# A change to a kernel

A Trainium2 kernel in raw Bass. Each change is traced through the code before it is run; then its result is given, and at the end why.

## The inputs

From the reference program:

~~~python
D_MODEL = 1024
BATCH = 1
SEQ = 512
DEPTH = 1
DSA_PATTERNS = ((128, 1), (512, 4), (2048, 16))
DSA_GROUPS = 3
DSA_HEADS = 8
DSA_HEAD_DIM = 64
DSA_WIDTH = DSA_HEADS * DSA_HEAD_DIM
DSA_BLOCK = 128
ROPE_THETA = 10000.0
GDN_HEADS = 8
GDN_KEY_DIM = 64
GDN_VAL_DIM = 64
GDN_K_WIDTH = GDN_HEADS * GDN_KEY_DIM
GDN_V_WIDTH = GDN_HEADS * GDN_VAL_DIM
GDN_CONV = 4
GDN_CHUNK = 64
NORM_EPS = 1e-6
IN_SIZES = (
    DSA_GROUPS * 3 * DSA_WIDTH,
    DSA_WIDTH,
    2 * GDN_K_WIDTH + GDN_V_WIDTH,
    GDN_V_WIDTH,
    GDN_HEADS,
    GDN_HEADS,
    D_MODEL,
    D_MODEL,
)
IN_WIDTH = sum(IN_SIZES)
GRID_W = 64
CTX_LEN = 256
HEAD_DIM = D_MODEL // 16
A_HEADS = 4
B_HEADS = 4
C_HEADS = 8
A_WIDTH = A_HEADS * HEAD_DIM
B_WIDTH = B_HEADS * HEAD_DIM
C_WIDTH = C_HEADS * HEAD_DIM
MIX_WIDTH = A_WIDTH + B_WIDTH + C_WIDTH
HGRN_CHUNK = 16
HGRN_F_FLOOR = 1e-20
RWKV_W_RANK = 64
RWKV_A_RANK = 64
RWKV_G_RANK = 128
RWKV_LN_EPS = 64e-5
NA_WIN_ROWS = 8
NA_WIN_COLS = 16
def setup_inputs(seed=0):
    out = dict(first_inputs(seed))
    for name, value in second_inputs(seed + 1).items():
        if name != "x":
            out[name + "_2"] = value
    return out
def setup_inputs(seed=0):
    import zlib
    import numpy as np
    out = dict(_drawn_inputs(seed))
    spreads = {}
    factors = {'gdn_norm_w': 3.034,
     'ctx_2': 13.748,
     'norm1_gain_2': 8.0,
     'norm2_gain_2': 37.808,
     'b_ada_2': 2.973,
     'hgrn_gn_gain_2': 64.0,
     'rwkv_w_up_2': 30.384,
     'rwkv_a0_2': 8.0,
     'rwkv_kk_scale_2': 200.0,
     'rwkv_k_a_2': 8.0,
     'rwkv_ln_gain_2': 200.0,
     'rwkv_ln_bias_2': 200.0,
     'na_q_gain_2': 64.0,
     'na_k_gain_2': 64.0,
     'na_rpb_2': 200.0,
     'b_router_group_2': 64.0,
     'b_router_expert_2': 64.0,
     'c_ctx_2': 6.438,
     'rwkv_w0_2': 8.0}
    for name, (base, spread) in spreads.items():
        noise = np.random.default_rng([zlib.crc32(name.encode()), seed]).standard_normal(out[name].shape)
        drawn = base * np.exp(spread * noise) if base else spread * noise
        out[name] = jnp.asarray(drawn.astype(out[name].dtype))
    for name, factor in factors.items():
        out[name] = (out[name] * factor).astype(out[name].dtype)
    return out
~~~

## The kernel

This version passes the check below. Parts that the changes do not touch are left out, as marked.

~~~python
import math
from contextlib import ExitStack
import numpy as np
import concourse.bass as bass
from concourse import mybir
F32 = mybir.dt.float32
ALU = mybir.AluOpType
ACT = mybir.ActivationFunctionType
AX = mybir.AxisListType
P = 128
S = 512
CTX = 256
T2 = CTX + S
D = 1024
KD = D // P
TT = S // P
# ... lines 17 to 19 left out
N_EXP = 32
# ... lines 21 to 23 left out
FT = D_EXP // P
# ... lines 25 to 34 left out
        self.eng, self.sem, self.n = eng, sem, 0
# ... lines 36 to 52 left out
        names = [n for n in self.sems if not n.startswith("soft")]
        self.handles = [nc.alloc_semaphore(f"{self.name}_{n}", num=mine + i) for i, n in enumerate(names)]
        s.sem = dict(zip(names, self.handles))
# ... lines 56 to 68 left out
    total = over or start + sum(share for share, prog in parts)
    spans, at = [], start
    for share, prog in parts:
# ... lines 72 to 91 left out
    total = sum(share for share, prog in parts)
    spans, at = [], 0.0
    for share, prog in parts:
# ... lines 95 to 110 left out
        self.before = [max((b for b in range(g) if self.slot[b] == self.slot[g]), default=None) for g in range(len(tiles))]
        self.nth = [self.slot[:g + 1].count(self.slot[g]) for g in range(len(tiles))]
        self.landed = [nc.alloc_semaphore(f"landed{i}") for i in range(self.N + 1)]
        self.used = nc.alloc_semaphore("used")
# ... lines 115 to 117 left out
    def tile(self, g):
        return self.extra if self.slot[g] == self.N else self.ring[:, self.slot[g]]
# ... lines 120 to 137 left out
class Pairs:
    SEMS = ["halved", "folded", "prod", "copied", "added"]
    def __init__(self, nc, K, at, source, folds, banks, plain=0, ready=None):
        self.nc, self.K, self.at, self.source, self.folds, self.banks, self.plain, self.ready = nc, K, at, source, folds, banks, plain, ready
# ... lines 142 to 148 left out
    def halve(eng, ns, sem, x, y, done=0):
        half = x.shape[1] // 2
# ... lines 151 to 189 left out
    def multiply(self, eng, sem, q, halved=(0, 0, 0, 0)):
# ... lines 191 to 193 left out
        half = kd // 2
        used = ws.used
# ... lines 196 to 208 left out
        folded, prod, copied, added = 4 * self.before(q), 5 * self.before(q), self.copies(q), 3 * self.before(q)
# ... lines 210 to 228 left out
            eng.wait_ge(sem["added"], added)
# ... lines 230 to 247 left out
        eng.wait_ge(sem["added"], added + 2)
# ... lines 249 to 258 left out
    def copy(self, eng, sem, q, i, raw, shape=None, unit=1):
# ... lines 260 to 265 left out
        to, ps = raw(tile)[:, cols.start // unit:cols.stop // unit], shape(ps) if shape else ps
        self.nc.scalar.activation(to, ps, ACT.Copy).then_inc(sem["copied"], 1)
    def add(self, eng, sem, q, i, raw, shape=None, unit=1):
        if q < self.plain:
            return
        ps, tile, cols = self.more(eng, sem, q, i)
        to, ps = raw(tile)[:, cols.start // unit:cols.stop // unit], shape(ps) if shape else ps
        self.nc.vector.tensor_tensor(to, ps, to, ALU.add).then_inc(sem["added"], 1)
# ... lines 274 to 285 left out
            eng.wait_ge(sem["added"], 3 * self.before(q) + 3 - i)
# ... lines 287 to 293 left out
        after = next(g, None)
# ... lines 295 to 322 left out
def projection(nc, K, h, tiles, banks, emptied=None, free=None, by_vector=False):
    n, first, ws = len(tiles), K.stream.take(len(tiles)), K.stream
    def place(t, out):
        bank, at, width = out[0], out[1], out[2]
# ... lines 327 to 376 left out
def feature_tile(to, ctx=True):
    outs = [(1, 0, CTX, part_of(0, CTX), True, to[:, 0:CTX].unsqueeze(1), CTX)] if ctx else []
    return Tile(outs + [(0, 0, S, part_of(CTX, S), True, to[:, -S:].unsqueeze(1), S)])
def token_tile(to, ctx=True):
# ... lines 381 to 397 left out
        for i, (to, of) in enumerate(pieces):
# ... lines 399 to 402 left out
        for to, of in ((cos, consts["cos1"]), (sin, consts["sin1"])):
# ... lines 404 to 406 left out
        for to, of in late:
            eng.dma_start(to, of).then_inc(sem["late"], 16)
        yield 1.0
        eng.wait_ge(sem["late"], 16 * len(late))
# ... lines 411 to 417 left out
                eng.wait_ge(sem["added"], k - 2)
            nc.scalar.activation(acc if k == 0 else square[:, k % 2], x[:, k], ACT.Square).then_inc(sem["squared"], 1)
        eng.wait_ge(sem["vecs"], 16)
        eng.wait_ge(sem["summed"], 1)
        nc.scalar.activation(rate, K.psum[:, sums], ACT.Ln, scale=1.0 / D, bias=K.eps).then_inc(sem["rooted"], 1)
        eng.wait_ge(sem["rooted"], 1)
        nc.scalar.activation(rate, rate, ACT.Exp, scale=-0.5).then_inc(sem["rooted"], 1)
# ... lines 425 to 427 left out
        eng.wait_ge(sem["added"], KD - 1)
        nc.tensor.matmul(K.psum[:, sums], K.ones, acc, start=True, stop=True).then_inc(sem["summed"], 1)
# ... lines 430 to 437 left out
                    eng.wait_ge(sem["added"], k - 1)
                nc.vector.tensor_tensor(acc, acc, square[:, k % 2], ALU.add).then_inc(sem["added"], 1)
# ... lines 440 to 453 left out
    nc.scalar.activation(rstd, rstd, ACT.Exp, scale=-0.5).then_inc(sem["rooted"], 1)
# ... lines 455 to 464 left out
                eng.wait_ge(sem["used"], k - 1)
            nc.scalar.activation(square[:, k % 2], ctx[:, k], ACT.Square).then_inc(sem["squared"], 1)
        yield 0.6
        eng.wait_ge(sem["used"], KD)
# ... lines 469 to 473 left out
            nc.tensor.matmul(K.psum[:, bank, :CTX], K.ones, square[:, k % 2], start=(k == 0), stop=(k == KD - 1)).then_inc(sem["used"], 1)
# ... lines 475 to 490 left out
        nc.scalar.activation(r1, r1, ACT.Exp, scale=-0.5).then_inc(sem["rooted"], 1)
        eng.wait_ge(sem["scaled"], 1)
        nc.scalar.activation(r12, r12, ACT.Ln, scale=1.0 / D, bias=K.eps).then_inc(sem["rooted"], 1)
        eng.wait_ge(sem["rooted"], 3)
        nc.scalar.activation(r12, r12, ACT.Exp, scale=-0.5).then_inc(sem["rooted"], 1)
# ... lines 496 to 516 left out
    bank = lambda g: (0, 2, 3, 5)[g % NB]
# ... lines 518 to 652 left out
                    m.then_inc(sem["summed"], 1)
# ... lines 654 to 666 left out
                    eng.wait_ge(sem["summed"], (TT - 1) * g + u + 1)
# ... lines 668 to 679 left out
    return Program(["summed", "emptied"] + two.SEMS, sync=ws.requests(first, n + nz), gpsimd=gpsimd, tensor=tensor, scalar=scalar, vector=vector)
# ... lines 681 to 686 left out
        for to, of in loads:
# ... lines 688 to 707 left out
def attention(nc, K, items, ready, s_sb, pt_sb, stat, take, sbanks, tbanks, mbank):
    pairs = [(items[i], items[i + 1]) for i in range(0, len(items), 2)]
# ... lines 710 to 843 left out
def dilated_attention(nc, K, sb, qk, v, window, causal, far, stat, gated):
# ... lines 845 to 852 left out
    with Stage(nc, "dsa", "scored", "masked", "lowered", "exped", "turned", "copied_act", "copied_dve", "mixed", "taken") as st:
        sem = st.sem
# ... lines 855 to 930 left out
        def _(act):
            act.preload_act_table_set(LOG_EXP)
            for u in range(n_units + 2):
# ... lines 934 to 941 left out
                if u >= 2 and u % 2 == 0:
# ... lines 943 to 945 left out
                    w, last = u - 2, keys(u - 2) * P
# ... lines 947 to 950 left out
def dilated_join(nc, K, z, order, far, stat, far_stat, gated, banks):
    low, den = stat[:, 0], stat[:, 1]
    cols = lambda x: x.rearrange("p t h -> p (t h)")
    def tensor(eng, sem):
        yield 0.0
        for t in range(TT):
            rows = slice(32 * t, 32 * t + 32)
# ... lines 958 to 964 left out
                eng.wait_ge(sem["weighed"], 1)
            if m >= 2:
                eng.wait_ge(sem["joined"], m - 1)
# ... lines 968 to 997 left out
        nc.vector.tensor_tensor(both, both, cols(den[:, 0]), ALU.mult).then_inc(sem["weighed"], 1)
# ... lines 999 to 1005 left out
                                    K.psum[:, banks[2 * (m % 2) + 1]].rearrange("p (i a) -> p i a", a=TT), ALU.mult).then_inc(sem["joined"], 1)
            eng.wait_ge(sem["joined"], m + 1)
# ... lines 1008 to 1016 left out
    K.stream.extra = sb("wring4", [P, KD * P])[:]
    K.gdn_gain = sb("gdn_gain", [P, S])
# ... lines 1019 to 1050 left out
    K.vecs2, K.rows2, K.reset = sb("vecs2", [P, N_VECS2]), sb("rows2", [P, 768]), sb("reset", [P, T2])
# ... lines 1052 to 1056 left out
    K.cond, K.b_ada, K.norm1, K.norm2 = take(16), take(48), take(8), take(8)
    K.hlb, K.mu, K.rw, K.na_gain, K.desc, K.eps_ln = take(8), take(9), take(18), take(2), take(8), take(1)
    K.count, K.one_row = take(SLOTS), take(N_EXP)
    K.mod, K.gains = sb("mod", [P, 48, 2]), sb("gains", [P, 3, KD])
def second_inputs(nc, K):
    K.far, K.inputs = ExitStack(), ExitStack()
    K.nqkv = [K.far.enter_context(nc.sbuf_tensor(n, shape, F32, side="right"))
              for n, shape in (("n_q", [P, 4, S]), ("n_k", [P, 4, T2]), ("n_v", [P, NCH, 512]))]
    K.h2 = K.inputs.enter_context(nc.sbuf_tensor("h2", [P, KD, T2], F32, side="right"))
# ... lines 1066 to 1100 left out
def merge_stage(nc, K, a, h, x1, spare, gatedB, merged):
    ph = ExitStack()
    def sb(name, shape):
        return ph.enter_context(nc.sbuf_tensor(name, shape, F32))
# ... lines 1105 to 1107 left out
    after = {}
# ... lines 1109 to 1116 left out
    with Stage(nc, "merge", "gated", "taken", "v", *two.SEMS, *[f"ada{j}" for j in range(ADA_SLOTS)],
               "vecs", "zero", "silud", "used", "adapted", "turned", "modded") as st:
        sem = st.sem
# ... lines 1120 to 1123 left out
                    sync.wait_ge(sem["used"], part - ADA_SLOTS + 1)
# ... lines 1125 to 1153 left out
                m.then_inc(sem["used"], 1)
# ... lines 1155 to 1188 left out
                        act.wait_ge(sem["used"], part + 1)
# ... lines 1190 to 1199 left out
        def _(dve):
# ... lines 1201 to 1211 left out
            for q in range(KD):
                for i in range(3):
                    two.add(dve, sem, q, i, raw(q))
                if q % 2:
                    for i in range(2):
                        up, x = raw(q)(i), 2 * (q // 2) + i
# ... lines 1218 to 1229 left out
def out_project(nc, K, src, x, gain, banks, sums, buffers, diffs, folds):
# ... lines 1231 to 1242 left out
        eng.wait_ge(sem["summed"], 2 * (KD - 2))
# ... lines 1244 to 1248 left out
    def vector(eng, sem):
        def total(t, which=(0, 1)):
            for i in which:
                eng.wait_ge(sem["squared"], 2 * t + i + 1)
                if t >= 2:
                    eng.wait_ge(sem["summed"], 2 * (t - 2) + i + 1)
                nc.vector.tensor_tensor(acc[:, i], acc[:, i], square[:, i], ALU.add).then_inc(sem["summed"], 1)
# ... lines 1256 to 1262 left out
            nc.vector.tensor_tensor(to, ps, to, ALU.add).then_inc(sem["added"], 1)
# ... lines 1264 to 1298 left out
                    eng.wait_ge(sem["summed"], 2 * (t - 2) + i + 1)
# ... lines 1300 to 1342 left out
def last_project(nc, K, a, wide, mix_r, x, gain, mixed, weights, pre, loads):
# ... lines 1344 to 1393 left out
        def add(t):
            eng.wait_ge(sem["squared"], t + 1)
            if t >= 2:
                eng.wait_ge(sem["added"], t - 1)
            nc.vector.tensor_tensor(acc, acc, K.tmp[:, t % 2], ALU.add).then_inc(sem["added"], 1)
# ... lines 1399 to 1407 left out
    def scalar(eng, sem):
# ... lines 1409 to 1417 left out
        nc.scalar.activation(pre.rate, K.psum[:, BACK, 0:TT * n_lg].rearrange("p (t n) -> p t n", n=n_lg)[:, :, N_LOGITS], ACT.Ln,
                             scale=1.0 / D, bias=K.eps).then_inc(sem["rooted"], 1)
# ... lines 1420 to 1434 left out
SEED, FIRST_LEVEL, PRELUDE = 8, 3, 0.4
def invert(nc, K, at, xt, n_batch, early, work, lanes, banks, seeds, seed_banks, apart):
    btw, xw, yw = work
    late = HD - early
# ... lines 1439 to 1448 left out
    rows = range(SEED - 2, -1, -1) if upper else range(1, SEED)
# ... lines 1450 to 1459 left out
    total, pre = len(steps), PRELUDE
# ... lines 1461 to 1478 left out
    def tensor(eng, sem):
# ... lines 1480 to 1497 left out
        def lay(g):
            eng.wait_ge(sem["cut0"], 1)
            if g == 1 or not apart:
                eng.wait_ge(sem["cut"], 1)
            for n, (x, lane, i) in enumerate((x, lane, i) for x in ((btw, yw)[g:g + 1] if apart else (btw, yw)) for lane in range(lanes) for i in range(4)):
                for h in halves:
                    m = nc.tensor.matmul(row(g, SEED - 1)[h, n], x[h, lane, i], eye[h], start=True, stop=True)
            m.then_inc(sem["laid"], 1)
# ... lines 1506 to 1910 left out
def gated_delta(nc, K, a, h, diffs, x1, join, held, gatedA, gatedB, merged):
    ph = ExitStack()
    def sb(name, shape, stack=ph):
        return stack.enter_context(nc.sbuf_tensor(name, shape, F32))
# ... lines 1915 to 2020 left out
ORDER = (list(range(NCH)), list(range(CT))[::-1] + list(range(CT, NCH))[::-1])
# ... lines 2022 to 2026 left out
class Projected:
    def __init__(self):
        self.contexts = (0, 1, 5, 6)
    def ready(self, eng, q):
# ... lines 2031 to 2214 left out
def hgrn_levels(nc, K, q, k, c, acc, e, f, banks):
    parts = [x[:].rearrange("p n t -> p (n t)")[:, i * 2 * S:(i + 1) * 2 * S].rearrange("p (n t) -> p n t", n=2)
             for x in (e, f) for i in range(3)]
    Q, KK = parts[0:3], parts[3:6]
# ... lines 2219 to 2222 left out
    def edges(lv):
        b = 1 << lv
        early = halves(c[:, 0:2, CTX:], lv)[0][:, :, :, b - 1:b]
        late = halves(c[:, 2:4, CTX:], lv)[1][:, :, :, 0:1]
        shape = [P, 2, S // (2 * b), b]
        return early.broadcast_to(shape), late.broadcast_to(shape)
    def vector(eng, sem):
# ... lines 2230 to 2240 left out
        def diff(i):
# ... lines 2242 to 2245 left out
            early, late = edges(lv)
# ... lines 2247 to 2252 left out
        def factors(i):
# ... lines 2254 to 2257 left out
            early, late = halves(KK[i % 3], lv)
# ... lines 2259 to 2378 left out
def hgrn(nc, K, h2, mix, others, x1):
    ph = ExitStack()
    def sb(name, shape, stack=ph):
        return stack.enter_context(nc.sbuf_tensor(name, shape, F32))
# ... lines 2383 to 2409 left out
NA_BLOCKS, NA_COLS, NA_KEYS, NA_FIRST = 4, 16, 32, (0, 8, 24, 32)
# ... lines 2411 to 2430 left out
def neighbourhood(nc, K, q, k, v, vw, mix, table, none, s_sb, pt_sb, stat):
    items, ready = [], []
# ... lines 2433 to 2451 left out
    def take(p, ps, inverse, link):
        to = by_column(mix[:, p % 4])[:, p // 4]
        rows = lambda x: x.rearrange("p (r n) -> p r n", n=NA_COLS)
# ... lines 2455 to 2458 left out
def rwkv_projections(nc, K, h2, p_mix, px, diffs, folds, banks):
    n, ws = 4, K.stream
    first = ws.take(2 * n + 1)
    last = first + 2 * n
# ... lines 2463 to 2600 left out
def rwkv(nc, K, ph, p_mix, kk, v_T, g_T, up_w, mix, filler, rep):
    def sb(name, shape, stack=ph):
        return stack.enter_context(nc.sbuf_tensor(name, shape, F32))
# ... lines 2604 to 2664 left out
def rwkv_direction(nc, K, d, up_w, r_, k_, p_mix, kk, v_T, bonus, y, filler, rep, end):
    ph = ExitStack()
    def sb(name, shape, stack=ph):
        return stack.enter_context(nc.sbuf_tensor(f"r{d}_{name}", shape, F32))
# ... lines 2669 to 2694 left out
def rwkv_rates(nc, K, d, up_w, p_mix, kk, k_, kd, ak, lw, ci, ce, e_tot, bias, bonus, banks):
    rows = slice(d * HD, (d + 1) * HD)
# ... lines 2697 to 2747 left out
def rwkv_decays(nc, K, kk, r_, kd, ak, lw, ci, ce, at, kke, koT, re, e_tot, banks, scores):
    share = 12 / 54
# ... lines 2750 to 2768 left out
    def scalar(eng, sem):
# ... lines 2770 to 2775 left out
        nc.scalar.activation(re[:], ci[:, :, CTX:], ACT.Exp, scale=RATE).then_inc(sem["exped"], 1)
# ... lines 2777 to 2780 left out
        for j in range(0, NCH, 2):
            yield (0.75 + 0.04 * j) * share
            eng.wait_ge(sem["turned"], j + 1)
            nc.scalar.activation(koT[:, j], K.psum[:, banks[j]], ACT.Copy).then_inc(sem["copied"], 1)
# ... lines 2785 to 2804 left out
def rwkv_products(nc, K, d, kke, koT, bt, cd, xt, v_T, re, e_tot, y, kz, wu, moves, end):
    first, last = ORDER[d][0], ORDER[d][-1]
    def moved_before(j):
        return j - (j > last)
    with Stage(nc, f"rw{d}", "keyed", "kcopied", "solved", "scopied", "moved", "mtaken", "read", "rtaken", "begun", "btaken", "scaled", "weighed", "v") as st:
        sem = st.sem
        @st.block.tensor
        def _(pe):
# ... lines 2813 to 2822 left out
            def solve(j):
                pe.wait_ge(sem["kcopied"], j + 1)
                if j >= 2:
                    pe.wait_ge(sem["scopied"], j - 1)
# ... lines 2827 to 2831 left out
            def move(j):
                pe.wait_ge(sem["scopied"], j + 1)
# ... lines 2834 to 2858 left out
                elif end:
                    pe.wait_ge(sem["weighed"], 2)
# ... lines 2861 to 2866 left out
            def weigh():
# ... lines 2868 to 2872 left out
                ins.then_inc(sem["weighed"], 1)
# ... lines 2874 to 2883 left out
        def _(act):
            def begin(j):
                if j >= CT and d == 0:
                    act.wait_ge(sem["begun"], j - CT + 1)
                    nc.scalar.activation(y[:, j - CT], K.psum[:, 7, 0:4 * HD], ACT.Copy).then_inc(sem["btaken"], 1)
            for j in range(NCH + 2):
                if j < NCH:
# ... lines 2891 to 2893 left out
                    nc.scalar.activation(kz[:, j % 2].rearrange("p w n -> p (w n)"), K.psum[:, j % 2], ACT.Copy).then_inc(sem["kcopied"], 1)
                if 1 <= j <= NCH:
# ... lines 2896 to 2900 left out
                    nc.scalar.activation(wu[:, (j - 1) % 2].rearrange("p w n -> p (w n)"), K.psum[:, 2 + (j - 1) % 2], ACT.Copy, scale=-1.0).then_inc(sem["scopied"], 1)
# ... lines 2902 to 2904 left out
        def _(dve):
# ... lines 2906 to 2910 left out
            for j in range(NCH):
                if end and j == 1:
# ... lines 2913 to 2915 left out
                    dve.wait_ge(sem["weighed"], 1)
                    nc.vector.tensor_copy(mean[:, 0:16], K.psum[:, 7, 0:16]).then_inc(sem["weighed"], 1)
                    dve.wait_ge(sem["weighed"], 2)
# ... lines 2919 to 2986 left out
def rwkv_scores(nc, K, d, r_, kk, kd, ak, both, bias, at, bt, cd, spare, small, banks):
    half = HD
# ... lines 2989 to 2993 left out
    early, late = (0, half) if d == 0 else (half, 0)
# ... lines 2995 to 3005 left out
    def pairs(x):
        return x.rearrange("p (r m) t -> p r m t", m=2)
    def scalar(eng, sem):
        def corner(j):
            eng.wait_ge(sem["taken"], 2 * j + 1)
            nc.scalar.activation(pairs(at[eh, j, :, 1]), score(2 * j, 0, eh, lh), ACT.Copy).then_inc(sem["corner"], 1)
# ... lines 3012 to 3105 left out
def router(nc, K, pre, lg, both, rank, weights, cnt, scr, bank, totals):
# ... lines 3107 to 3125 left out
    def vector(eng, sem):
# ... lines 3127 to 3156 left out
        nc.vector.reciprocal(pre.std, pre.rate)
# ... lines 3158 to 3160 left out
        nc.vector.tensor_tensor(rank, K.psum[:, bank, 0:N_EXP * TT].rearrange("p (e t) -> p e t", t=TT), both, ALU.mult)
        eng.wait_ge(sem["ranked"], 2)
        nc.vector.tensor_copy(cnt, K.psum[:, totals, 0:N_EXP])
# ... lines 3164 to 3166 left out
        nc.scalar.activation(gx, gx, ACT.Exp).then_inc(sem["e"], 1)
        yield 0.8
        eng.wait_ge(sem["x"], 2)
        nc.scalar.activation(ratio, ratio, ACT.Exp).then_inc(sem["e"], 1)
    return Program(["v", "x", "e", "both", "ranked"], tensor=tensor, vector=vector, scalar=scalar)
def chosen(nc, to, f, fg):
    return nc.vector.tensor_tensor(to.rearrange("p (g e) t -> p t g e", g=N_GRP), over_heads(fg, 8),
# ... lines 3174 to 3180 stand in the diff
    cnt, more, base, t32 = (pscr[:, 4, :, i] for i in range(4))
    m = pscr[:, 5:9].rearrange("p a e t -> p (a e t)").rearrange("p (x e) -> p x e", e=N_EXP)
    m2 = pscr[:, 9:13].rearrange("p a e t -> p (a e t)").rearrange("p (x e) -> p x e", e=N_EXP)
    x = K.count[:, 0:N_EXTRA]
    last = S // SLOTS - 1
    over_tokens = lambda ap: ap.unsqueeze(1).broadcast_to([P, N_EXP, TT])
    link(nc.vector.tensor_scalar(r.rearrange("p e t -> p (e t)"), K.psum[:, bank, 0:N_EXP * TT], -1.0, None, ALU.add))
    link(nc.vector.tensor_scalar(q, r, float(SLOTS), None, ALU.is_lt))
    link(nc.vector.memset(q[:, STORED:], 0.0))
    link(nc.vector.tensor_scalar(t32, K.count[:, 0:N_EXP], float(SLOTS), None, ALU.mult))
    link(nc.vector.tensor_tensor(t1, r, over_heads(t32, TT), ALU.add))
    link(nc.vector.tensor_tensor(t1, t1, q, ALU.mult))
    link(nc.vector.tensor_scalar(more, cnt, float(SLOTS), None, ALU.is_gt))
    for j in range(2, last + 1):
        link(nc.vector.scalar_tensor_tensor(more, cnt, float(SLOTS * j), more, ALU.is_gt, ALU.add))
    yield
    for i, f in enumerate((f1, f2)):
        link(chosen(nc, choice, f, fg))
        for of, to in ((t1, pos), (q, kept)):
# ... lines 3200 to 3203 left out
            else:
                link(nc.vector.tensor_tensor(kept[:, i], t32[:, 0:TT], weights[:, i], ALU.mult))
# ... lines 3206 to 3225 left out
    nc.vector.tensor_copy(lots_i[:], lots[:, 0]).then_inc(ready, 1)
def experts(nc, K, a, x1, mod, gains, out, result, expert_w, pre):
# ... lines 3228 to 3230 left out
    def sb(name, shape, stack=ph, dt=F32):
        return stack.enter_context(nc.sbuf_tensor(name, shape, dt))
    h_tok = sb("m_htok", [P, TT, D])
    rank = sb("m_rank", [P, N_EXP, TT])
    weights, kept, share = sb("m_weights", [P, 2, TT]), sb("m_kept", [P, 2, TT]), sb("m_share", [P, N_EXP, TT])
# ... lines 3236 to 3245 left out
    with ExitStack() as p2:
        W = ExpertBuffers(nc, K, p2)
# ... lines 3248 to 3251 left out
class ExpertWeights:
    N, EARLY = 9, 4
    def __init__(self, nc, K, a, stack, x1):
# ... lines 3255 to 3258 left out
        half = lambda x, s, dh: (self.tile, KD, slice(s * FT, (s + 1) * FT), x[dh])
# ... lines 3260 to 3273 left out
    def wait(self, eng, c):
        eng.wait_ge(self.landed[c % self.N], self.full[c])
    def tile(self, c, k):
        slot = c % self.N
        if slot == 2 * self.EARLY:
            return self.x1[:]
        return self.rings[slot // self.EARLY][:, slot % self.EARLY].rearrange("p (k n) -> p k n", k=k)
class ExpertBuffers:
    def __init__(self, nc, K, stack):
        def one(name, shape):
            return stack.enter_context(nc.sbuf_tensor(f"m_{name}", shape, F32))
# ... lines 3285 to 3288 left out
GATHER, UP, TURN, DOWN = 0, 2, 4, 5
# ... lines 3290 to 3301 left out
def gathered_copy(nc, K, W, pre, n, ks):
    for k in ks:
        at = (k % 4) * P
        m = nc.scalar.activation(W.xg[:, k].rearrange("p s n -> p (s n)")[:, :n], K.psum[:, GATHER + k // 4, at:at + n], ACT.Identity,
                                 scale=pre.gain[:, k:k + 1], bias=pre.shift[:, k:k + 1])
    return m
def lot_up(nc, K, W, s, weights, first=0):
    for k, w in enumerate(weights, first):
        for i in range(2):
            m = nc.tensor.matmul(K.psum[i * SLOTS:(i + 1) * SLOTS, UP + s], W.xg[:, k, s], w[i], start=(k == 0), stop=(k == KD - 1))
    return m
def lot_gate(nc, K, W, s):
    return nc.scalar.activation(W.sg[s][SLOTS:], K.psum[0:SLOTS, UP + s], ACT.Silu)
def lot_hide(nc, K, W, s):
    return nc.vector.tensor_tensor(W.hid[s * SLOTS:(s + 1) * SLOTS], W.sg[s][SLOTS:], K.psum[SLOTS:, UP + s], ALU.mult)
def lots_turn(nc, K, W):
    for f in range(FT):
        m = nc.tensor.transpose(K.psum[:, TURN, f * P:(f + 1) * P], W.hid[:, f * P:(f + 1) * P], K.ident[:])
    return m
def lots_down(nc, K, W, dh, weights):
    for f in range(FT):
        for s, w in enumerate(weights):
            at = slice(s * SLOTS, (s + 1) * SLOTS)
            m = nc.tensor.matmul(K.psum[at, DOWN + dh], W.hid_t[:, f, at], w[:, f], start=(f == 0), stop=(f == FT - 1))
    return m
def rows_half(nc, K, W, dh, n, gain_row):
# ... lines 3328 to 3339 stand in the diff
        used, per = weights.used, 6
        def further(eng, body):
            eng.wait_ge(sem["ready"], 1)
            n = eng.value_load(n_lots[0:1, 0:1], min_val=0, max_val=N_EXTRA)
            with eng.If(n > 0):
                with eng.Fori(0, n) as x:
                    body(x)
        @st.block.sync
        def _(sync):
            for c in range(weights.N, per * pairs):
                sync.wait_ge(used, c - weights.N + 1)
                weights.request(sync, c)
            def body(x):
                sync.wait_ge(used, per * pairs)
                e = sync.value_load(lots_i[0:1, bass.ds(x, 1)], min_val=0, max_val=N_EXP - 1)
                sync.dma_start(w_lo, expert_weights(a["w_in"][:, 0], e)).then_inc(sem["m_loaded"], 16)
                sync.dma_start(w_hi, expert_weights(a["w_in"][:, 1], e)).then_inc(sem["m_loaded"], 16)
                for dh in range(2):
                    sync.dma_start(wd[:, dh * FT:(dh + 1) * FT], expert_weights(a["w_down"][:, dh], e)).then_inc(sem["m_loaded"], 16)
# ... lines 3359 to 3374 stand in the diff
        @st.block.tensor
        def _(pe):
            def gather(i):
                pe.wait_ge(sem["selected"], 2 * i + 2)
                if i >= 1:
                    pe.wait_ge(sem["xcopied"], 2 * i)
                lot_gather(nc, K, W, h_tok, True, range(KD // 2)).then_inc(sem["half"], 1)
# ... lines 3382 to 3434 stand in the diff
                lot_gather(nc, K, W, h_tok, False).then_inc(sem["m_gathered"], 1)
                pe.wait_ge(sem["m_loaded"], x * 64 + 64)
                pe.wait_ge(sem["m_xcopied"], x + 1)
                lot_up(nc, K, W, 0, [(w[:, k], w[:, FT + k]) for w in (w_lo, w_hi) for k in range(FT)]).then_inc(sem["m_upped"], 1)
# ... lines 3439 to 3452 stand in the diff
        def _(act):
            act.preload_act_table_set(SILU)
            def copy(i):
                act.wait_ge(sem["half"], i + 1)
                if i >= 1:
                    act.wait_ge(used, per * (i - 1) + 4)
                gathered_copy(nc, K, W, pre, P, range(KD // 2)).then_inc(sem["xcopied"], 1)
                act.wait_ge(sem["gathered"], i + 1)
# ... lines 3461 to 3467 stand in the diff
                    act.wait_ge(used, per * i + 2 * s + 2)
# ... lines 3469 to 3487 stand in the diff
                act.wait_ge(sem["m_upped"], x + 1)
                lot_gate(nc, K, W, 0).then_inc(sem["m_gated"], 1)
                act.wait_ge(sem["m_turned"], x + 1)
                nc.scalar.activation(W.pile[:SLOTS], K.psum[:SLOTS, GATHER], ACT.Copy)
                nc.scalar.activation(W.hid_t[:, :, :SLOTS], K.psum[:, TURN].rearrange("p (f n) -> p f n", f=FT)[:, :, :SLOTS], ACT.Copy).then_inc(sem["m_tcopied"], 1)
            further(act, body)
        @st.block.vector
        def _(dve):
# ... lines 3496 to 3514 stand in the diff
            select(0)
            select(1)
            for i in range(pairs):
                for s in range(2):
                    dve.wait_ge(sem["gated"], 2 * i + s + 1)
                    if i >= 1:
# ... lines 3521 to 3547 stand in the diff
                nc.vector.tensor_scalar(first, lots[:, 1, bass.ds(x, 1)], float(SLOTS), None, ALU.mult).then_inc(sem["m_v"], 1)
                dve.wait_ge(sem["m_v"], x * 2 + 1)
                nc.vector.tensor_scalar(own, slots, first, None, ALU.add).then_inc(sem["m_v"], 1)
                dve.wait_ge(sem["m_v"], x * 2 + 2)
                lot_select(nc, K, W, 0, rank[:, bass.ds(e, 1), :].rearrange("p o t -> p (o t)"), own).then_inc(sem["m_selected"], 1)
                dve.wait_ge(sem["m_gathered"], x + 1)
                weigh_slots(W.sel[:, :, 0], share[:, bass.ds(e, 1), :].rearrange("p o t -> p (o t)")).then_inc(sem["m_shared"], 1)
# ... lines 3555 to 3557 left out
                rows_half(nc, K, W, 0, SLOTS, gain_row)
                rows_half(nc, K, W, 1, SLOTS, gain_row).then_inc(sem["m_rcopied"], 1)
                dve.wait_ge(sem["m_piled"], x + 1)
                dve.wait_ge(sem["added"], x * KD + KD)
                for j in range(len(ends)):
                    add(j, j)
            further(dve, body)
def second_block(nc, K, a, x1, out):
    ph = ExitStack()
    def sb(name, shape, stack=ph):
        return stack.enter_context(nc.sbuf_tensor(name, shape, F32))
    mod, gains = K.mod, K.gains
    with ExitStack() as p1:
# ... lines 3571 to 3574 left out
        late = sb("late", [P, 7168], p1)
# ... lines 3576 to 3605 left out
        expert_w, pre = ExpertWeights(nc, K, a, ph, x1), Logits(nc, ph, gains[:, 2], mod[:, 24:32, 0])
# ... lines 3607 to 3613 left out
def build(nc, a, out):
# ... lines 3615 to 3631 left out
    x1 = sb("x1", [P, KD, S])
# ... lines 3633 to 3658 left out
def rows(v):
    return np.ascontiguousarray(np.broadcast_to(v.reshape(1, -1), (P, v.size)))
def constants():
# ... lines 3662 to 3670 left out
    level = np.stack([m | m.T for m in low], 1)
# ... lines 3672 to 3686 left out
def second_arrays(c, ctx, c_ctx, norm1_gain, norm2_gain, w_ada, b_ada, w_in, w_out, hgrn_lb_logits, hgrn_gn_gain,
# ... lines 3688 to 3713 left out
    for b in (0, 1, NA_BLOCKS - 1):
# ... lines 3715 to 3718 left out
        down = row[None, :] - qr[:, None] + 7
# ... lines 3720 to 3759 left out
~~~

## The check

Each version is built for the chip and then run in the instruction-level simulator with its race detector on. The run must end, and the outputs must be finite and agree with the reference within bounds. A version can fail by a data race, a semaphore race, a deadlock, NaN or inf, wrong values, a read of memory that it has not written, or a refusal by the build. The simulator fills memory that was never written with NaN and refuses most reads of bytes that still belong to an earlier tile.

## Change 1, to the kernel above

~~~diff
--- before.py
+++ after.py
@@ -3174,7 +3174,7 @@
                                    f.unsqueeze(2).broadcast_to([P, TT, N_GRP, 8]), ALU.mult)
 SLOTS = 64
 N_EXTRA = 2 * S // SLOTS
-STORED = N_EXP - 2
+STORED = N_EXP - 4
 def place(nc, K, link, ready, bank, scr, pos, weights, kept, share, lots, lots_i, n_lots, pscr):
     fg, f1, f2 = picks(scr)
     q, r, t1, choice = (pscr[:, i] for i in range(4))
@@ -3328,12 +3328,15 @@
     return nc.vector.tensor_tensor(W.rows[:n, dh * 512:(dh + 1) * 512], K.psum[:n, DOWN + dh], gain_row[dh][:n], ALU.mult)
 def experts_stage(nc, K, a, h_tok, rank, result, W, weights, slots, place_rest, pos, kept, share, lots, lots_i, n_lots, gain_row, out, pre):
     pairs, last = N_EXP // 2, N_EXP // 2 - 1
+    late = (last - 1, last)
     fetched = [weights.rings[1][:, i].rearrange("p (t d) -> p t d", t=TT) for i in (2, 3)]
+    total = weights.x1[:].rearrange("p k n -> p (k n)").rearrange("p (t d) -> p t d", t=TT)
+    shares = W.pile[:], K.level[:].rearrange("p l n -> p (l n)")[:, :S]
     w_lo, w_hi, wd = (weights.tile(c, KD) for c in (0, 1, 2))
-    ends = ((0, 0), (1, 0), (0, 1), (1, 1), (2, 0), (2, 1), (3, 0), (3, 1))
-    piles = (2, 3, 1, 7, 4, 0, 5, 6)
+    ends = ((0, 0), (1, 0), (2, 0), (3, 0), (0, 1), (1, 1), (2, 1), (3, 1))
+    before, piles = (0, 1, 7), (0, 1, 7, 2, 3, 4, 5, 0)
     with Stage(nc, "moe", "selected", "half", "gathered", "xcopied", "gated", "made", "turned", "tcopied", "rcopied", "stored", "placed",
-               "ready", "shared", "sturned", "scopied", "weighed", "summed", "joined", "piled", "added", "out",
+               "ready", "shared", "sturned", "scopied", "laid", "joined", "weighed", "summed", "piled", "added", "out",
                "m_loaded", "m_selected", "m_gathered", "m_xcopied", "m_upped", "m_gated", "m_hidden", "m_shared", "m_turned", "m_tcopied",
                "m_downed", "m_rcopied", "m_piled", "m_over", "m_v", *[f"soft{i}" for i in range(2 * TT)]) as st:
         sem = st.sem
@@ -3359,16 +3362,18 @@
                 sync.wait_ge(sem["added"], x * KD + 2 * KD)
                 sync.sem_inc(sem["m_over"], 1)
             further(sync, body)
+            sync.wait_ge(sem["added"], TT)
+            sync.dma_start(out[:, :, 0:512], total[:, :, 0:512]).then_inc(sem["out"], 16)
             for t in range(TT):
-                sync.wait_ge(sem["added"], ends.index((t, 1)) + 1)
-                sync.dma_start(out[:, t], fetched[0][:, t]).then_inc(sem["out"], 16)
-            sync.wait_ge(sem["stored"], 16 * last)
-            sync.wait_ge(sem["out"], 16 * TT)
+                sync.wait_ge(sem["added"], TT + t + 1)
+                sync.dma_start(out[:, t, 512:], total[:, t, 512:]).then_inc(sem["out"], 16)
+            sync.wait_ge(sem["stored"], 16 * (last - 1))
+            sync.wait_ge(sem["out"], 16 * (TT + 1))
         @st.block.gpsimd
         def _(pool):
             pool.wait_ge(sem["ready"], 1)
-            pool.wait_ge(used, per * last)
-            pool.wait_ge(sem["stored"], 16 * last)
+            pool.wait_ge(used, per * last - 1)
+            pool.wait_ge(sem["stored"], 16 * (last - 1))
             for t in range(TT):
                 for i in range(2):
                     pool.indirect_dma_start(fetched[i][:, t], None, result, bass.IndirectOffsetOnAxis(ap=pos[:, i, t:t + 1], axis=0)).then_inc(sem[f"soft{2 * t + i}"], 16)
@@ -3382,53 +3387,70 @@
                 if i >= 1:
                     turn(i - 1)
                 lot_gather(nc, K, W, h_tok, True, range(KD // 2, KD)).then_inc(sem["gathered"], 1)
-            def up(i):
-                for s in range(2):
-                    c = per * i + 2 * s
-                    if i >= 1:
-                        pe.wait_ge(sem["made"], 2 * (i - 1) + s + 1)
-                    for h in range(2):
-                        pe.wait_ge(sem["xcopied"], 2 * i + h + 1)
-                        weights.wait(pe, c + h)
-                        w = weights.tile(c + h, KD)
-                        lot_up(nc, K, W, s, [(w[:, k], w[:, FT + k]) for k in range(FT)], FT * h).then_inc(used, 1)
+            def up(i, s):
+                c = per * i + 2 * s
+                if i >= 1:
+                    pe.wait_ge(sem["made"], 2 * (i - 1) + s + 1)
+                for h in range(2):
+                    pe.wait_ge(sem["xcopied"], 2 * i + h + 1)
+                    weights.wait(pe, c + h)
+                    w = weights.tile(c + h, KD)
+                    lot_up(nc, K, W, s, [(w[:, k], w[:, FT + k]) for k in range(FT)], FT * h).then_inc(used, 1)
             def turn(i):
                 pe.wait_ge(sem["made"], 2 * i + 2)
                 if i >= 1:
                     pe.wait_ge(sem["tcopied"], i)
                 lots_turn(nc, K, W).then_inc(sem["turned"], 1)
-            def down(i):
-                pe.wait_ge(sem["tcopied"], i + 1)
-                for dh in range(2):
-                    c = per * i + 4 + dh
-                    weights.wait(pe, c)
-                    if i >= 1:
-                        pe.wait_ge(sem["rcopied"], 2 * (i - 1) + dh + 1)
-                    w = weights.tile(c, KD)
-                    lots_down(nc, K, W, dh, [w[:, 0:FT], w[:, FT:]]).then_inc(used, 1)
-            def turn_shares(n):
+            def down(i, dh):
+                c = per * i + 4 + dh
+                weights.wait(pe, c)
+                if i >= 1:
+                    pe.wait_ge(sem["rcopied"], 2 * (i - 1) + dh + 1)
+                w = weights.tile(c, KD)
+                lots_down(nc, K, W, dh, [w[:, 0:FT], w[:, FT:]]).then_inc(used, 1)
+            def turn_shares(n, bank):
                 for t in range(TT):
-                    m = nc.tensor.transpose(K.psum[:n, GATHER, t * P:(t + 1) * P], W.sel[:, t].rearrange("p s n -> p (s n)")[:, :n], K.ident)
+                    m = nc.tensor.transpose(K.psum[:n, bank, t * P:(t + 1) * P], W.sel[:, t].rearrange("p s n -> p (s n)")[:, :n], K.ident)
                 return m
-            def pile(j, n, bank):
+            def pile(j, n, bank, share):
                 t, h = ends[j]
-                return nc.tensor.matmul(K.psum[:, bank], W.pile[:n, t * P:(t + 1) * P], W.rows[:n, h * 512:(h + 1) * 512], start=True, stop=True)
+                return nc.tensor.matmul(K.psum[:, bank], share[:n, t * P:(t + 1) * P], W.rows[:n, h * 512:(h + 1) * 512], start=True, stop=True)
+            def lay():
+                pe.wait_ge(sem["rcopied"], 2 * last)
+                pe.wait_ge(sem["scopied"], 2)
+                for j in range(len(ends)):
+                    if j >= len(before):
+                        pe.wait_ge(sem["joined"], j - len(before) + 1)
+                    pile(j, P, before[j % len(before)], shares[0]).then_inc(sem["laid"], 1)
+            def finish(h):
+                pe.wait_ge(sem["rcopied"], 2 * last + 1 + h)
+                for j in range(h * TT, h * TT + TT):
+                    if j == 0:
+                        pe.wait_ge(sem["joined"], len(ends))
+                    if j == len(ends) - 1:
+                        pe.wait_ge(sem["added"], 1)
+                    pile(j, P, piles[j], shares[1]).then_inc(sem["piled"], 1)
             gather(0)
             for i in range(pairs):
-                up(i)
+                up(i, 0)
+                if i == last:
+                    lay()
+                up(i, 1)
                 if i < last:
                     gather(i + 1)
                 else:
-                    pe.wait_ge(sem["shared"], 1)
-                    turn_shares(P).then_inc(sem["sturned"], 1)
                     turn(i)
-                down(i)
-            pe.wait_ge(sem["ready"], 1)
-            pe.wait_ge(sem["scopied"], 1)
-            for j in range(len(ends)):
-                bank = piles[j]
-                pe.wait_ge(sem["rcopied"], 2 * last + 1 + max(ends[j][1], 1 if bank == DOWN + 1 else 0))
-                pile(j, P, bank).then_inc(sem["piled"], 1)
+                pe.wait_ge(sem["tcopied"], i + 1)
+                down(i, 0)
+                if i + 1 in late:
+                    pe.wait_ge(sem["shared"], late.index(i + 1) + 1)
+                    if i + 1 == last:
+                        pe.wait_ge(sem["scopied"], 1)
+                    turn_shares(P, 7).then_inc(sem["sturned"], 1)
+                if i == last:
+                    finish(0)
+                down(i, 1)
+            finish(1)
             def body(x):
                 pe.wait_ge(sem["m_selected"], x + 1)
                 pe.wait_ge(sem["added"], x * KD + KD)
@@ -3439,14 +3461,14 @@
                 pe.wait_ge(sem["m_shared"], x + 1)
                 pe.wait_ge(sem["m_hidden"], x + 1)
                 lots_turn(nc, K, W)
-                turn_shares(SLOTS).then_inc(sem["m_turned"], 1)
+                turn_shares(SLOTS, GATHER).then_inc(sem["m_turned"], 1)
                 pe.wait_ge(sem["m_tcopied"], x + 1)
                 for dh in range(2):
                     m = lots_down(nc, K, W, dh, [wd[:, dh * FT:(dh + 1) * FT]])
                 m.then_inc(sem["m_downed"], 1)
                 pe.wait_ge(sem["m_rcopied"], x + 1)
                 for j in range(len(ends)):
-                    m = pile(j, SLOTS, j)
+                    m = pile(j, SLOTS, j, shares[0])
                 m.then_inc(sem["m_piled"], 1)
             further(pe, body)
         @st.block.scalar
@@ -3461,7 +3483,7 @@
                 gathered_copy(nc, K, W, pre, P, range(KD // 2, KD)).then_inc(sem["xcopied"], 1)
             copy(0)
             for i in range(pairs):
-                if i >= 1:
+                if 1 <= i < last:
                     act.wait_ge(sem["rcopied"], 2 * i)
                     act.dma_start(result[(i - 1) * P:i * P, :], W.rows[:]).then_inc(sem["stored"], 16)
                 for s in range(2):
@@ -3469,19 +3491,16 @@
                     if i >= 1:
                         act.wait_ge(sem["made"], 2 * (i - 1) + s + 1)
                     lot_gate(nc, K, W, s).then_inc(sem["gated"], 1)
-                if i == last:
-                    act.wait_ge(sem["sturned"], 1)
-                    nc.scalar.activation(W.pile[:], K.psum[:, GATHER], ACT.Copy).then_inc(sem["scopied"], 1)
                 act.wait_ge(sem["turned"], i + 1)
                 if i >= 1:
                     act.wait_ge(used, per * i)
                 nc.scalar.activation(W.hid_t[:].rearrange("p f n -> p (f n)"), K.psum[:, TURN], ACT.Copy).then_inc(sem["tcopied"], 1)
                 if i < last:
                     copy(i + 1)
-            act.wait_ge(sem["ready"], 1)
-            for t in range(TT):
-                act.wait_ge(sem[f"soft{2 * t}"], 16)
-                nc.scalar.activation(fetched[0][:, t], fetched[0][:, t], ACT.Copy, scale=kept[:, 0, t:t + 1]).then_inc(sem["weighed"], 1)
+                if i + 1 in late:
+                    n = late.index(i + 1)
+                    act.wait_ge(sem["sturned"], n + 1)
+                    nc.scalar.activation(shares[n], K.psum[:, 7], ACT.Copy).then_inc(sem["scopied"], 1)
             def body(x):
                 act.wait_ge(sem["m_gathered"], x + 1)
                 gathered_copy(nc, K, W, pre, SLOTS, range(KD)).then_inc(sem["m_xcopied"], 1)
@@ -3496,19 +3515,27 @@
             def select(i):
                 if i >= 1:
                     dve.wait_ge(sem["gathered"], i)
+                if i == last:
+                    dve.wait_ge(sem["sturned"], 1)
                 for s in range(2):
                     lot_select(nc, K, W, s, rank[:, 2 * i + s], slots).then_inc(sem["selected"], 1)
-            def total(t):
-                dve.wait_ge(sem["weighed"], t + 1)
-                dve.wait_ge(sem[f"soft{2 * t + 1}"], 16)
-                nc.vector.scalar_tensor_tensor(fetched[0][:, t], fetched[1][:, t], kept[:, 1, t:t + 1], fetched[0][:, t], ALU.mult, ALU.add).then_inc(sem["summed"], 1)
-            def join(t):
-                dve.wait_ge(sem["summed"], t + 1)
-                nc.vector.scalar_tensor_tensor(fetched[0][:, t], h_tok[:, t], pre.std[:, t:t + 1], fetched[0][:, t], ALU.mult, ALU.add).then_inc(sem["joined"], 1)
+            def half(x, j):
+                t, h = ends[j]
+                return x[:, t, h * 512:(h + 1) * 512]
+            def join(j):
+                dve.wait_ge(sem["laid"], j + 1)
+                nc.vector.scalar_tensor_tensor(half(total, j), half(h_tok, j), pre.std[:, ends[j][0]:ends[j][0] + 1], K.psum[:, before[j % len(before)]],
+                                               ALU.mult, ALU.add).then_inc(sem["joined"], 1)
+            def fetch(t):
+                for i in range(2):
+                    dve.wait_ge(sem[f"soft{2 * t + i}"], 16)
+                    if i == 0:
+                        dve.wait_ge(sem["joined"], len(ends))
+                    else:
+                        dve.wait_ge(sem["weighed"], t + 1)
+                    nc.vector.scalar_tensor_tensor(total[:, t], fetched[i][:, t], kept[:, i, t:t + 1], total[:, t], ALU.mult, ALU.add).then_inc(sem[("weighed", "summed")[i]], 1)
             def add(j, bank):
-                t, h = ends[j]
-                to = fetched[0][:, t, h * 512:(h + 1) * 512]
-                return nc.vector.tensor_tensor(to, to, K.psum[:, bank], ALU.add).then_inc(sem["added"], 1)
+                return nc.vector.tensor_tensor(half(total, j), half(total, j), K.psum[:, bank], ALU.add).then_inc(sem["added"], 1)
             def weigh_slots(to, of):
                 return nc.vector.tensor_tensor(to, to, of.unsqueeze(len(of.shape)).broadcast_to(to.shape), ALU.mult)
             rest = place_rest(Chain(dve, sem["placed"]), sem["ready"])
@@ -3521,27 +3548,27 @@
                         dve.wait_ge(sem["turned"], i)
                     lot_hide(nc, K, W, s).then_inc(sem["made"], 1)
                     if i == last and s == 0:
-                        dve.wait_ge(sem["gathered"], pairs)
-                        weigh_slots(W.sel[:], share[:, 2 * last:].rearrange("p e t -> p t e")).then_inc(sem["shared"], 1)
+                        for j in range(len(ends)):
+                            join(j)
+                if i + 1 in late:
+                    dve.wait_ge(sem["gathered"], i + 2)
+                    weigh_slots(W.sel[:], share[:, 2 * i + 2:2 * i + 4].rearrange("p e t -> p t e")).then_inc(sem["shared"], 1)
                 if i + 2 < pairs:
                     select(i + 2)
                 next(rest, None)
-                if i >= 1:
+                if 1 <= i < last:
                     dve.wait_ge(sem["stored"], 16 * i)
                 for dh in range(2):
                     if i == last:
-                        total(dh)
+                        fetch(2 * dh)
+                        fetch(2 * dh + 1)
                     dve.wait_ge(used, per * i + 5 + dh)
                     rows_half(nc, K, W, dh, P, gain_row).then_inc(sem["rcopied"], 1)
-            total(2)
-            join(0)
-            total(3)
-            for t in range(1, TT):
-                join(t)
-            for j in range(len(ends)):
-                dve.wait_ge(sem["joined"], ends[j][0] + 1)
-                dve.wait_ge(sem["piled"], j + 1)
-                add(j, piles[j])
+                    if i == last:
+                        for j in range(dh * TT, dh * TT + TT):
+                            dve.wait_ge(sem["piled"], j + 1)
+                            dve.wait_ge(sem["summed"], ends[j][0] + 1)
+                            add(j, piles[j])
             first, own = W.sg[1][:, SLOTS:SLOTS + 1], W.sg[1][:, :SLOTS]
             def body(x):
                 e = dve.value_load(lots_i[0:1, bass.ds(x, 1)], min_val=0, max_val=N_EXP - 1)
~~~

### Trace

1. The hunks, in order.
 - `STORED`: 30 becomes 28.
 - Setup: `late = (14, 15)` since `pairs` = 16 and `last` = 15. `total` is a view of `x1` as [P, 4, 1024]. `shares` is `W.pile` and the first 512 columns of `K.level`. `ends` now lists all four first halves, then all four second halves. `before` = (0, 1, 7), `piles` = (0, 1, 7, 2, 3, 4, 5, 0). Semaphore `laid` is new.
 - Sync: one output DMA for the first halves, four for the second halves. `stored` total is 16*14.
 - Pool: the fetch waits on `used` 89 and `stored` 224.
 - PE: `up` and `down` split by `s` and `dh`, share transposes go to bank 7, and `lay` and `finish` are added.
 - Act: no store at i = 15, two copies into `shares`, and the weighing of fetched rows removed.
 - DVE: `select(15)` waits `sturned`; `join`, `fetch` and `add` work on `total`; the order of the tail is new.

2. Does `STORED` = 28 agree with what is stored? Act stores at i = 1..14, rows (i-1)*128 to i*128, so pairs 0..13, which is experts 0..27 and 1792 rows. `memset(q[:, STORED:], 0.0)` zeroes the mask for experts 28..31, and `t1` is multiplied by `q`, so a token of those experts contributes index 0 with `kept` zero. Row 0 is stored. Fourteen DMAs add up to `stored` = 224 = 16 * (last - 1). The count closes.

3. Who last uses the memory behind `total` and `fetched`? The ring has 9 slots and 96 chunks. Slot 8 (`x1`) holds chunk 89 last, since 98 is past the end; that is pair 14, `down(14, 1)`, with `used` = 90. DVE waits `used` 14*6+5+1 = 90 at i = 14, before `join(0)` at i = 15. Slots 6 and 7 hold 87 and 88 last, and `used` 89 covers chunks 0..88 because the PE increments in chunk order. The Trainium skill says matmuls complete in program order. Both reuses are ordered.

4. Share path at i = 13 and 14.
 - DVE at i = 13 waits `gathered` 15, that is `gather(14)`, then multiplies `W.sel` and raises `shared` to 1. PE issues `gather(14)` before `down(13, 0)`, then waits `shared` 1 and writes bank 7. `select(15)` waits `sturned` 1 before overwriting `W.sel`. `down(13, 0)` needs `rcopied` 25, from i = 12, so no cycle.
 - At i = 14, `gathered` 16, `shared` 2 and `scopied` 1 precede the second transpose into bank 7.
 - Act copies after `sturned` 1 and 2 into `W.pile` and `K.level`.
 - Is `share` written by i = 13? The lines of `place` that write it and count its yields are left out. The allocation and extent of `K.level` are left out too.

5. `lay` at i = 15. It waits `rcopied` 30 (pair 14's rows) and `scopied` 2. Banks 0 and 1 held `gather(15)`; `up(15, 0)` already waited `xcopied` 32. Bank 7 was read by act before `scopied` 2. The first trips j = 0, 1, 2 go to banks 0, 1, 7; j = 3 waits `joined` 1; j = 7 waits `joined` 5. DVE joins after `lot_hide` s = 0, which needs only `up(15, 0)` and the gate. `up(15, 1)` comes after `lay`, and nothing in `lay` needs it. It advances. Each join has one PSUM input, which the vector engine allows, and writes SBUF.

6. `turn(15)`, then `down(15, 0)`. `turn(15)` waits `made` 32, so gate and hide reads of banks 2 and 3 are done. `down(15, 0)` waits `rcopied` 29 and brings `used` to 95. `finish(0)` then waits `rcopied` 31 and `joined` 8 and piles j = 0..3 into banks 0, 1, 7, 2. Nothing blocks PE here if DVE reaches `rows_half` of dh = 0.

7. DVE tail at i = 15, dh = 0, by hand.
 - `fetch(2 * dh)` and `fetch(2 * dh + 1)` are `fetch(0)` and `fetch(1)`. Each waits two soft semaphores, and its second instruction increments `summed` through `("weighed", "summed")[i]`. `summed` is 2 afterwards. Pool's gathers need `ready`, `used` 89 and `stored` 224, all reachable by this point.
 - It waits `used` 95, runs `rows_half` and raises `rcopied` to 31.
 - Next is `for j in range(dh * TT, dh * TT + TT)`, so j = 0, 1, 2, 3, with `dve.wait_ge(sem["summed"], ends[j][0] + 1)`.
 - j = 0: `ends[0]` = (0, 0), `summed` 1, met. j = 1: (1, 0), `summed` 2, met. j = 2: (2, 0), `piled` 3 arrives from `finish(0)`, and then `summed` 3 is wanted.

8. Can anything else raise `summed` to 3? The old increment in the old `total` function is deleted. The only remaining increment is in `fetch`, on this same DVE program. `fetch(2)` stands in the dh = 1 trip, after this wait. DVE is stopped at the wait and cannot issue it. The new order of `ends` puts tokens 2 and 3 among the first four entries, while the fetch loop supplies only tokens 0 and 1 before them. The semaphore stays at 2 on every schedule.

9. What follows from the stop. PE can still issue `down(15, 1)`, then `finish(1)` waits `rcopied` 32, which DVE never gives. Sync waits `added` 4 and sees 2, so the output DMAs never start. The stage cannot end.

10. Remaining places. `finish(1)` bank 0 for j = 7 waits `added` 1, after the first add read bank 0. Banks 4 and 5 for j = 5 and 6 were read by act's `tcopied` and DVE's first `rows_half`. Bank 6 is left to `down(15, 1)`. In the output tail, `added` 4 covers the first halves and 5..8 the second halves, and the five DMAs add up to 16 * 5. These close.

11. Weighing. The unseen extents of `K.level` and the yields of `place` are open but show no fault in the printed lines. The self-wait in step 7 is certain and independent of data, since each instruction before it can proceed. The forecast is a hang on the vector engine at j = 2, waiting for `summed` 3 with the value at 2.

Verdict before the run: it deadlocks (chance of passing: 3 in 100).

### Result

The version deadlocked.

~~~text
DeadlockException: Deadlock detected!
simulate(): machine quiescent with 22 timeline(s) still parked — deadlock:
  Core 0: DVE waits for an instruction of its own.
  The program has branches, so an instruction said to be still to come may never run.
  Core 0: DVE is stuck at I-17095 (TensorTensor, kernel.py:3538): moe_summed (Sem204) is 2 and must be >= 3. DVE I-17104 (TensorScalarPtr, kernel.py:3536) would add 1, but comes 6 instructions after this wait, on the same engine; 1 more instruction would add to it.
  Core 0: SP is stuck at I-14529 (DMACopy, kernel.py:3366): moe_added (Sem206) is 2 and must be >= 4. DVE I-17095 (TensorTensor, kernel.py:3538) would add 1, but DVE is stuck at it; 13 more instructions would add to it.
  Core 0: ACT is stuck at I-17215 (EventSemaphore): barrier_Pool_Activation_PE_DVE_SP_release (Sem97) is 0 and must be >= 1. PL I-17224 (EventSemaphore) would add 4, but comes 1 instruction after I-17223, where PL is stuck.
  Core 0: PL is stuck
~~~

## Trying a fix

Steps 7 and 8 of the trace found it: DVE's `add` at j = 2 waits at `moe_summed` 2 for 3, while `fetch(2)` stands in the dh = 1 trip. SP's wait at `moe_added` 2 for 4 follows. All four fetches must precede the first adds.

~~~diff
--- before.py
+++ after.py
@@ -3560,7 +3560,7 @@
                     dve.wait_ge(sem["stored"], 16 * i)
                 for dh in range(2):
-                    if i == last:
-                        fetch(2 * dh)
-                        fetch(2 * dh + 1)
+                    if i == last and dh == 0:
+                        for t in range(TT):
+                            fetch(t)
                     dve.wait_ge(used, per * i + 5 + dh)
                     rows_half(nc, K, W, dh, P, gain_row).then_inc(sem["rcopied"], 1)
~~~

With four fetches first, `summed` is 4 before j = 0 to 3, and no fetch waits on `piled` or on `rcopied` 31. Pool needs only `ready`, `used` 89 and `stored` 224, so no cycle appears. `finish(1)` then gets `rcopied` 32 and `added` 1. The remaining risk is in what the stop hid: the last adds, the output DMAs, the extra lots and the values, whose printed counts close. Chance of passing: 86 in 100.

The patched version passed the check.

The run confirms that the stop is gone and that nothing it hid fails in the simulator on the paths that the run took; the patched version was not run on a chip. The patch cures the fault. "All four fetches must precede the first adds" is too strong: adds 0 and 1 need only `fetch(0)` and `fetch(1)`. The first `rows_half`, and so `finish(0)`, now comes behind `fetch(2)` and `fetch(3)`. By the printed waits, issuing each fetch just ahead of its tile's first add would also serve; that was not run.

## Why change 1 failed

An engine cannot be released by an increment that stands later in its own program. The rule comes from the code and the message, and the Trainium skill on PSUM states that VectorE's queue is strict FIFO. In the kernel before the change, all four `total` calls and all joins stood ahead of the adds. A chip would hang at the same wait; that is not run.

The trace in hindsight. The forecast was right, and steps 7 and 8 decided it. Step 4 left open the writing of `share` and the extent of `K.level`, both on left-out lines; the patched version keeps those uses and passed the check, which settles them for the simulator.

To carry over. When a change moves waits, or the increments that they count, within one engine's program, as a reordered index list or a split over loop trips does, walk that program in order. At each wait on a semaphore that only this engine raises, compare the count awaited with the increments already issued.
